# A change to a kernel

A Trainium2 kernel in Tile. Each change is traced through the code before it is run; then its result is given, and at the end why.

## The inputs

From the reference program:

~~~python
D_MODEL = 1024
BATCH = 1
SEQ = 256
DEPTH = 2
A_HEADS = 4
A_HEAD_DIM = 128
D_A = A_HEADS * A_HEAD_DIM
CHUNK = 128
B_GROUPS = 4
D_B = D_MODEL - D_A
B_CONV = 3
D_IN_AB = 2 * D_A + 3 * D_B
D_RNN = D_MODEL
LRU_HEADS = 8
LRU_HEAD_DIM = D_RNN // LRU_HEADS
C_CONV = 4
LRU_C = 8.0
N_GROUPS = 4
EXPERTS_PER_GROUP = 8
N_EXPERTS = N_GROUPS * EXPERTS_PER_GROUP
TOP_K = 2
D_EXPERT = 512
MOE_BLOCK = 128
N_EVEN = (DEPTH + 1) // 2
N_ODD = DEPTH // 2
EPS = 1e-6
POOL_WINDOWS = (2, 4, 8, 16)
POOL_GROUPS = len(POOL_WINDOWS)
POOL_GROUP_DIM = D_MODEL // 8
POOL_DIM = POOL_GROUPS * POOL_GROUP_DIM
POOL_WMAX = max(POOL_WINDOWS)
HEAD_DIM = 64
N_Q_HEADS = D_MODEL // 128
N_KV_HEADS = 2
GQA_GROUP = N_Q_HEADS // N_KV_HEADS
ATTN_DIM = N_Q_HEADS * HEAD_DIM
KV_DIM = N_KV_HEADS * HEAD_DIM
WINDOW = 128
BLOCK = 128
ROPE_THETA = 500000.0
ROT_DIM = HEAD_DIM // 4
N_BRANCHES = 2
IN_DIM = POOL_DIM + ATTN_DIM + 2 * KV_DIM + N_BRANCHES * D_MODEL
D_FF = 2816
def setup_inputs(seed=0):
    out = dict(first_inputs(seed))
    for name, value in second_inputs(seed + 1).items():
        if name != "x":
            out[name + "_2"] = value
    return out
def setup_inputs(seed=0):
    import zlib
    import numpy as np
    out = dict(_drawn_inputs(seed))
    spreads = {}
    factors = {'c_b_a': 8.0,
     'c_b_x': 5.849,
     'moe_b_rg': 4.089,
     'q_norm_2': 8.0,
     'k_norm_2': 8.0,
     'sinks_2': 46.118}
    for name, (base, spread) in spreads.items():
        noise = np.random.default_rng([zlib.crc32(name.encode()), seed]).standard_normal(out[name].shape)
        drawn = base * np.exp(spread * noise) if base else spread * noise
        out[name] = __import__('jax').numpy.asarray(drawn.astype(out[name].dtype))
    for name, factor in factors.items():
        out[name] = (out[name] * factor).astype(out[name].dtype)
    return out
~~~

## The kernel

This version passes the check below. Parts that the changes do not touch are left out, as marked.

~~~python
import math
from contextlib import ExitStack
from itertools import cycle
import numpy as np
import concourse.bass as bass
import concourse.tile as tile
from concourse import mybir
from concourse.bass import ds
from concourse._compat import with_exitstack
F32 = mybir.dt.float32
F32R = mybir.dt.float32r
BF16 = mybir.dt.bfloat16
I32 = mybir.dt.int32
AF = mybir.ActivationFunctionType
OP = mybir.AluOpType
AX = mybir.AxisListType
PSUM = bass.MemoryType.PSUM
D = 1024
T = 256
NB = T // 128
KT = D // 128
NE, NG, EPG = 32, 4, 8
CAP = 64
DE = 512
DFF = 2816
EPS = 1e-6
CH = 2048
NEG = -1.0e30
GELU_C = 0.044715
GELU_S = math.sqrt(2.0 / math.pi)
POOL_WINDOWS = (2, 4, 8, 16)
PADW = 16
SLOTS = {"ring": 5, "kx": 7, "ws": 3, "k8": 6, "s2": 5, "s1": 10}
LRU_ORDER = [(0, 0), (0, 1), (0, 2), (1, 0), (0, 3), (0, 4), (0, 5), (1, 1), (0, 6), (0, 7)] + [(1, j) for j in range(2, 8)]
COLS = {}
ROWS = {}
CONSTS = {}
def _lay(table, items):
    at = 0
    for name, n in items:
        table[name] = (at, n)
        at += n
    return at
N_COLS = _lay(COLS, [("mix0", 8), ("ffn0", 8), ("mix1", 8), ("ffn1", 8)]
              + [(f"{n}{l}", 8) for l in range(2) for n in ("f1_", "mx_", "f2_")]
              + [("a_ln", 4), ("bconv", 12), ("cconv", 32), ("cconvb", 8), ("cba", 8), ("cbx", 8),
                 ("clam", 8), ("pscale0", 4), ("pscale1", 4)])
N_ROWS = _lay(ROWS, [("rb0", 36), ("rb1", 36), ("qk0", 128), ("qk1", 128), ("sink0", 8), ("sink1", 8)])
N_CONSTS = _lay(CONSTS, [("ident", 128), ("mask", 256), ("iota", CAP), ("wg", 4), ("we", 32), ("cos", 16),
                         ("sin", 16), ("inv", 64), ("tri", 128), ("causal", 128)])
N_KEPT = CONSTS["tri"][0]
@with_exitstack
def build(ctx: ExitStack, tc: tile.TileContext, i, out, until=None):
    nc = tc.nc
    V, S, P, G = nc.vector, nc.scalar, nc.tensor, nc.gpsimd
    keep = ctx.enter_context(tc.tile_pool(name="keep", bufs=1))
    pool = ctx.enter_context(tc.tile_pool(name="pool", bufs=1))
    psum = ctx.enter_context(tc.tile_pool(name="psum", bufs=4, space=PSUM))
    ctx.enter_context(tc.manual_schedule())
    def k8(shape, name, dt=F32, tag="k8"):
        return pool.tile(shape, dt, name=name, tag=tag, bufs=SLOTS[tag])
    def s2(shape, name, dt=F32):
        return pool.tile(shape, dt, name=name, tag="s2", bufs=SLOTS["s2"])
    def s1(shape, name, dt=F32):
        return pool.tile(shape, dt, name=name, tag="s1", bufs=SLOTS["s1"])
    def tiny(shape, name, dt=F32, bufs=2):
        return pool.tile(shape, dt, name=name, bufs=bufs)
    def pair_k8(name, shape):
        return tuple(k8(shape, f"{name}{q}", F32R) for q in ("h", "l"))
    X = keep.tile([128, NB, D], F32, name="X")
    colt = keep.tile([128, N_COLS], F32, name="colt")
    cst = keep.tile([128, N_KEPT], F32, name="cst")
    rowt = keep.tile([128, N_ROWS], F32, name="rowt")
# ... lines 74 to 79 left out
    mhalf = keep.tile([128, 20], F32, name="mhalf")
    V.memset(mhalf, -0.5)
    warm = keep.tile([128, 1], F32, name="warm")
    S.activation(warm, mhalf[:, 0:1], AF.Tanh)
    def spread(t, ap, n):
        nc.sync.dma_start(t, bass.AP(tensor=ap.tensor, offset=ap.offset, ap=[[0, 128], [1, n]]))
    def col(name, j=None):
        a, w = COLS[name]
        return colt[:, a:a + w] if j is None else colt[:, a + j:a + j + 1]
    def row(name):
        a, w = ROWS[name]
        return rowt[:, a:a + w]
    def const(name):
        a, w = CONSTS[name]
        return cst[:, a:a + w]
    ident = const("ident")
    ones_b = keep.tile([128, 128], BF16, name="ones_b")
    V.memset(ones_b, 1.0)
    tri_b = keep.tile([128, 128], BF16, name="tri_b")
    def rsqrt(o, v):
        G.tensor_tensor(o, v, mhalf[:, :v.shape[-1]], OP.pow)
    class Stream:
        def __init__(self, ap, tags):
            self.ap, self.tags = ap, tags
            self.at, self.tiles = 0, []
        def ahead(self, n):
            while len(self.tiles) < min(n, self.ap.shape[0]):
                t = k8([128, CH], "wchunk", tag=next(self.tags))
                part = CH if self.tiles else CH // 2
                for c in range(0, CH, part):
                    nc.sync.dma_start(t[:, c:c + part], self.ap[len(self.tiles)][:, c:c + part])
                self.tiles.append(t)
        def units(self, width):
            c, a = divmod(self.at, CH)
            self.ahead(c + 1)
            self.at += width
            return self.tiles[c][:, a:a + width]
    class Pipe:
        def __init__(self):
            self.live, self.done = [], set()
        def add(self, gen):
            self.live.append(gen)
        def step(self):
            live, self.live = self.live, []
            self.live = [g for g in live if next(g, self) is not self] + self.live
        def until(self, *keys):
            while not self.done.issuperset(keys):
                self.step()
        def drain(self):
            while self.live:
                self.step()
            self.done.clear()
    pipe = Pipe()
    class Split:
        def __init__(self, stream):
            self.stream = stream
            self.left = (stream.ap.shape[0] * CH - stream.at) // 1024
            self.q = []
        def start(self, n):
            lo = []
            while len(self.q) < n and self.left:
                self.left -= 1
                w = self.stream.units(1024)
                g = k8([128, 2, 1024], "wsplit", F32R, tag="ws")
                S.activation(g[:, 0, :], w, AF.Copy)
                lo.append((g, w))
                self.q.append((g[:, 0, :], g[:, 1, :]))
            return lo
        def end(self, lo):
            for g, w in lo:
                V.tensor_tensor(g[:, 1, :], w, g[:, 0, :], OP.subtract)
        def fill(self, n):
            self.end(self.start(n))
        def __call__(self, held=0):
            if not self.q:
                self.fill(1)
            g = self.q.pop(0)
            lo = self.start(SLOTS["ws"] - 1 - held)
            pipe.step()
            self.end(lo)
            return g
    def bank(tag):
        return psum.tile([128, 512], F32, name=tag)
    def wst(o, w, x, nk, wcol=0):
        for k in range(nk):
            c = wcol + k * 128
            wh, wl = w[0][:, c:c + 128], w[1][:, c:c + 128]
            xh, xl = x[0][:, k, :], x[1][:, k, :]
            P.matmul(o, wh, xh, start=k == 0, stop=False)
            P.matmul(o, wh, xl, start=False, stop=False)
            P.matmul(o, wl, xh, start=False, stop=k == nk - 1)
    def tst(outs, b, x, k, w, wcols, first, last):
        sl = slice(b * 128, (b + 1) * 128)
        for n, (xi, wi) in enumerate(((0, 0), (0, 1), (1, 0))):
            for o, (c0, c1) in zip(outs, wcols):
                P.matmul(o, x[xi][:, k, sl], w[wi][:, c0:c1], start=first and n == 0, stop=last and n == 2)
    HALVES = ((0, 512), (512, 1024))
    def acc_banks():
        return [[bank("A") for _ in range(2)] for _ in range(NB)]
    class Update:
        def __init__(self, add=lambda b, h: None, late=lambda: None):
            self.add, self.late = add, late
    def acc_update(acc, scale, late):
        def add(b, h):
            xs = X[:, b, h * 512:(h + 1) * 512]
            V.scalar_tensor_tensor(xs, acc[b][h], scale, xs, OP.mult, OP.add)
        return Update(add, late)
    def split_evac(hi, lo, src, scale):
        S.activation(hi, src, AF.Copy, scale=scale)
        V.scalar_tensor_tensor(lo, src, scale, hi, OP.mult, OP.subtract)
    def split_sb(hi, lo, src):
        S.activation(hi, src, AF.Copy)
        V.tensor_tensor(lo, src, hi, OP.subtract)
    def squares(ss, b):
        for h in range(2):
            scr = s2([128, 512], "scr")
            S.activation(scr, X[:, b, h * 512:(h + 1) * 512], AF.Square, scale=D ** -0.5, accum_out=ss[:, h:h + 1])
    def inv_rms(r, ss):
        v = tiny([128, 1], "v")
        V.tensor_scalar(v, ss[:, 0:1], ss[:, 1:2], EPS, OP.add, OP.add)
        rsqrt(r, v)
    def transposed(b, h):
        p = bank("B")
        for k in range(4):
            P.transpose(p[:, k * 128:(k + 1) * 128], X[:, b, (4 * h + k) * 128:(4 * h + k + 1) * 128], ident)
        return p
    def normed(upd, gain, w):
        xt = pair_k8("xt", [128, KT, T])
        rs = tiny([128, NB], "rs")
        ss = tiny([128, NB, 2], "ssb")
        for b in range(NB):
            ps = []
            for h in range(2):
                upd.add(b, h)
                ps.append(transposed(b, h))
            if b == 0:
                upd.late()
            xs = [x[:, :, b * 128:(b + 1) * 128] for x in xt]
            ts = {}
            for n in range(5):
                if n < 4:
                    k = slice(2 * n, 2 * n + 2)
                    ts[n] = s1([128, 2, 128], "xs")
                    V.tensor_tensor(ts[n], ps[n // 2][:, (n % 2) * T:(n % 2 + 1) * T].rearrange("p (k t) -> p k t", k=2),
                                    col(gain)[:, k, None].to_broadcast([128, 2, 128]), OP.mult)
                    S.activation(xs[0][:, k, :], ts[n], AF.Copy)
                if n > 0:
                    k = slice(2 * n - 2, 2 * n)
                    V.tensor_tensor(xs[1][:, k, :], ts[n - 1], xs[0][:, k, :], OP.subtract)
            if b == 1:
                w.fill(2)
            squares(ss[:, b, :], b)
        for b in range(NB):
            inv_rms(rs[:, b:b + 1], ss[:, b, :])
        def over():
            p = bank("B")
            for b in range(NB):
                P.transpose(p[:, b * 128:(b + 1) * 128], rs[:, b:b + 1].to_broadcast([128, 128]), ident)
            r = s1([128, T], "rt")
            S.activation(r, p[:, :T], AF.Copy)
            return r
        return xt, rs, over
    def gelu2(x, n):
        t = (s2 if n > T else s1)([128, n], "gel")
        S.activation(t, x, AF.Square)
        yield
        V.scalar_tensor_tensor(t, t, 1.0 / GELU_C, x, OP.add, OP.mult)
        yield
        S.activation(t, t, AF.Tanh, scale=GELU_S * GELU_C)
        yield
        V.scalar_tensor_tensor(x, t, 1.0, x, OP.add, OP.mult)
    def out_tail(acc, y, gs, ks):
        def mm(n, b):
            tst(acc[b], b, *y(ks[n]), gs[n], HALVES, False, n == 1)
        for n, b in ((0, 0), (1, 0), (0, 1)):
            mm(n, b)
        return lambda: mm(1, 1)
    def out_product(y, w, nk, scale):
        acc = acc_banks()
        for k in range(nk - 2):
            g = w()
            pipe.until(("y", k))
            for b in range(NB):
                tst(acc[b], b, y, k, g, HALVES, k == 0, False)
        gs = [w(), w(1)]
        pipe.until(*[("y", k) for k in range(nk)])
        late = out_tail(acc, lambda k: (y, k), gs, (nk - 2, nk - 1))
        pipe.drain()
        return acc_update(acc, scale, late)
    def v_like(w, banks, xt, cols, per):
        for k in range(0, KT, per):
            g = w()
            for kk in range(per):
                for b in range(NB):
                    tst([banks[b]], b, xt, k + kk, g, ((kk * cols, (kk + 1) * cols),), k + kk == 0, k + kk == KT - 1)
    def mixer_ab(upd):
        st = Stream(i["w_ab"], RING1)
# ... lines 277 to 279 left out
        ws = s2([128, 4, 128], "ws")
# ... lines 281 to 310 left out
        def prepare():
            V.tensor_copy(tri_b, tri[:, 0, :])
            V.tensor_tensor(ws, ws, tri[:, 1:2, :].to_broadcast([128, 4, 128]), OP.mult)
            V.tensor_tensor(rr, rt, rt, OP.mult)
            yield
        def u_work(f, p):
            V.tensor_tensor(u[:, f, :], p[:, :T], rt, OP.mult)
            yield
            yield from gelu2(u[:, f, :], T)
        def gates_work(f, ps):
            gc = s1([128, T], "gc")
            cp = s1([128, T + 2], "cp")
# ... lines 323 to 336 left out
            for b in range(NB):
                P.matmul(q[:, b * 128:(b + 1) * 128], vn[:, b, f * 128:(f + 1) * 128], ws[:, f, :], start=True, stop=True)
            yield
            m = s1([128, T], "mx")
            V.scalar_tensor_tensor(m.rearrange("p (b t) -> p b t", b=NB), q[:, :T].rearrange("p (b t) -> p b t", b=NB),
                                   col("a_ln", f), wsb[:, f:f + 1, :].to_broadcast([128, NB, 128]), OP.mult, OP.add)
            V.scalar_tensor_tensor(m, u[:, f, :], 0.5, m, OP.mult, OP.mult)
            V.tensor_tensor(cv, cv, ps[2][:, :T], OP.mult)
            yield
            for n, src in enumerate((m, cv)):
# ... lines 347 to 356 left out
        for f in range(4):
            ps = []
            for n in range(3):
                p = bank("A" if n == 0 else "B")
                wst(p[:, :T], w(), xt, KT)
                ps.append(p)
                if n == 0:
                    pipe.add(gates_work(f, ps))
            if f == 2:
                pipe.add(lru_consts())
        return out_product(y, w, KT, 1.0)
    def log_sigmoid(ls):
        n = KT
        z, u, a = (tiny([128, n], f"ls{q}", bufs=1) for q in range(3))
        lam = col("clam")
        V.tensor_scalar(z, lam, -1.0, None, OP.mult)
        V.tensor_tensor(z, z, lam, OP.max)
        yield
        S.activation(u, z, AF.Exp, scale=-1.0)
        yield
        V.tensor_scalar(a, u, 2.0, None, OP.add)
# ... lines 378 to 388 left out
    def lru_consts():
        ls = tiny([128, KT], "ls", bufs=1)
        yield from log_sigmoid(ls)
        yield
        V.tensor_scalar(lru[0], ls, 4.0, None, OP.mult)
        V.tensor_scalar(lru[1], ls, -2.0, None, OP.mult)
        V.tensor_scalar(lru[2], col("cba"), 0.5, None, OP.mult)
        V.tensor_scalar(lru[3], col("cbx"), 0.5, None, OP.mult)
    lru = [keep.tile([128, KT], F32, name=f"lru{n}") for n in range(4)]
    def mixer_rglru(upd):
        ls4, lsm2, hba, hbx = lru
        st = Stream(i["w_c"], RING1)
        wax = st.units(CH)
        w = Split(st)
        w.fill(1)
        xt, rs, over = normed(upd, "mix1", w)
        aa, tt, gx, gt = (k8([128, KT, T], n) for n in ("aa", "tt", "gx", "gt"))
        def r_work(j, p):
            xp = s1([128, T + 3], "xp")
            G.memset(xp[:, 0:3], 0.0)
            V.tensor_tensor(xp[:, 3:], p[:, :T], rt, OP.mult)
            xr = s1([128, T], "xr")
            V.tensor_scalar(xr, xp[:, 0:T], col("cconv", j), col("cconvb", j), OP.mult, OP.add)
            for k in (1, 2, 3):
                V.scalar_tensor_tensor(xr, xp[:, k:k + T], col("cconv", 8 * k + j), xr, OP.mult, OP.add)
            yield
            q = bank("A")
            P.matmul(q[:, :T], wax[:, j * 256:j * 256 + 128], xr, start=True, stop=True)
            P.matmul(q[:, T:], wax[:, j * 256 + 128:j * 256 + 256], xr, start=True, stop=True)
            yield
            t, a, g = tt[:, j, :], aa[:, j, :], gx[:, j, :]
            S.activation(t, q[:, :T], AF.Tanh, scale=0.5, bias=hba[:, j:j + 1])
            S.activation(g, q[:, T:], AF.Tanh, scale=0.5, bias=hbx[:, j:j + 1])
            S.activation(a, t, AF.Exp, scale=ls4[:, j:j + 1], bias=ls4[:, j:j + 1])
            S.activation(t, t, AF.Tanh, scale=lsm2[:, j:j + 1], bias=lsm2[:, j:j + 1])
            yield
            V.scalar_tensor_tensor(g, g, 1.0, xr, OP.add, OP.mult)
            G.tensor_scalar(a, a, 1.0, None, OP.add)
            G.tensor_tensor(a, a, t, OP.mult)
            pipe.done.add(("r", j))
            d = s1([128, T], "d")
            G.tensor_scalar(d, a, -1.0, 2.0, OP.mult, OP.add)
            G.tensor_scalar(a, a, -1.0, 1.0, OP.mult, OP.add)
            G.tensor_tensor(g, g, d, OP.mult)
        def g_work(j, p):
            V.tensor_tensor(gt[:, j, :], p[:, :T], rt, OP.mult)
            yield
            yield from gelu2(gt[:, j, :], T)
            pipe.done.add(("g", j))
        def roots():
            while not pipe.done.issuperset(("r", j) for j in range(KT)):
                yield
            for h in range(2):
                S.activation(tt[:, 4 * h:4 * h + 4, :], tt[:, 4 * h:4 * h + 4, :], AF.Sqrt)
            for j in range(KT):
                pipe.add(y_work(j))
                if j % 2:
                    yield
# ... lines 447 to 460 left out
        for part, j in LRU_ORDER:
            p = bank("B")
            wst(p[:, :T], w(), xt, KT)
            if rt is None:
                rt = over()
            pipe.add((g_work if part else r_work)(j, p))
            if (part, j) == (0, KT - 1):
                pipe.add(roots())
        y = pair_k8("xt", [128, KT, T])
        pipe.done.add("y")
        return out_product(y, w, KT, 1.0)
    def moe(l, upd):
        st = Stream(i["w_moe"][l].rearrange("e c p n -> (e c) p n"), RING1)
        xT = k8([128, KT, T], "xT")
        wr = tiny([128, KT, 36], "wr", bufs=1)
        G.dma_start(wr, i["w_r"][l])
        x = pair_k8("x", [128, NB, D])
        Gt = tiny([128, NB, NE], "Gt", bufs=1)
        rk = tiny([128, NB, NE], "rk", bufs=1)
        rn = tiny([128, NB], "rn", bufs=1)
        mc = tiny([128, 1], "mc", I32, bufs=1)
        gain = f"ffn{l}"
        st.ahead(SLOTS["ring"] + SLOTS["kx"])
        gates = route(l, upd, x, xT, wr, Gt, rk, rn, mc)
        def between():
            gates()
            overflow(l, xT, gain, Gt, rk, rn, mc)
        return experts(st, x, gain, Gt, rk, between)
    def route(l, upd, x, xT, wr, Gt, rk, rn, mc):
        def sm(shape, name, dt=F32):
            return tiny(shape, name, dt, bufs=1)
        gain = col(f"ffn{l}")
        L = sm([128, NB, 36], "L")
        def x_lo(b):
            V.scalar_tensor_tensor(x[1][:, b, :], X[:, b, :], rn[:, b:b + 1], x[0][:, b, :], OP.mult, OP.subtract)
        bias = row(f"rb{l}")
        G.tensor_tensor(wr, wr, gain[:, :, None].to_broadcast([128, KT, 36]), OP.mult)
        for b in range(NB):
            sl = slice(b * 128, (b + 1) * 128)
            for h in range(2):
                upd.add(b, h)
                pr = transposed(b, h).rearrange("p (k t) -> p k t", k=4)
                if h:
                    V.tensor_copy(xT[:, 4:8, sl], pr)
                else:
                    S.activation(xT[:, 0:4, sl], pr, AF.Copy)
            if b == 0:
                upd.late()
            ss = tiny([128, 2], "ss")
            squares(ss, b)
            inv_rms(rn[:, b:b + 1], ss)
            p = bank("B")
            for k in range(KT):
                P.matmul(p[:, :36], xT[:, k, sl], wr[:, k, :], start=k == 0, stop=k == KT - 1)
            V.scalar_tensor_tensor(L[:, b, :], p[:, :36], rn[:, b:b + 1], bias, OP.mult, OP.add)
            S.activation(x[0][:, b, :], X[:, b, :], AF.Copy, scale=rn[:, b:b + 1])
            if b == 0:
                x_lo(b)
        def first_max(src, n, wname, m, oh, tmp, red):
            bc = [128, NB, n]
            V.tensor_reduce(m, src, AX.X, OP.max)
            V.tensor_tensor(tmp, src, m[:, :, None].to_broadcast(bc), OP.is_equal)
            V.tensor_tensor(tmp, tmp, const(wname)[:, None, :].to_broadcast(bc), OP.mult)
            V.tensor_reduce(red, tmp, AX.X, OP.max)
            V.tensor_tensor(oh, tmp, red[:, :, None].to_broadcast(bc), OP.is_equal)
        gl = L[:, :, 0:4]
        gm, red = sm([128, NB], "gm"), sm([128, NB], "red")
        ohg, tg = sm([128, NB, 4], "ohg"), sm([128, NB, 4], "tg")
        first_max(gl, 4, "wg", gm, ohg, tg, red)
        V.tensor_scalar(ohg, ohg, -NEG, NEG, OP.mult, OP.add)
        em = sm([128, NB, NE], "em")
        V.tensor_tensor(em.rearrange("p b (g e) -> p b g e", g=NG), L[:, :, 4:36].rearrange("p b (g e) -> p b g e", g=NG),
                        ohg[:, :, :, None].to_broadcast([128, NB, NG, EPG]), OP.add)
        m1, m2 = sm([128, NB], "m1"), sm([128, NB], "m2")
        o1, o2, te = sm([128, NB, NE], "o1"), sm([128, NB, NE], "o2"), sm([128, NB, NE], "te")
        first_max(em, NE, "we", m1, o1, te, red)
        V.scalar_tensor_tensor(em, o1, 4.0 * NEG, em, OP.mult, OP.add)
        first_max(em, NE, "we", m2, o2, te, red)
        A = sm([128, NB, NE], "Ab", BF16)
        V.tensor_tensor(A, o1, o2, OP.add)
        x_lo(1)
        p = bank("B")
        P.matmul(p[:, 0:NE], tri_b, A[:, 0, :], start=True, stop=True)
        P.matmul(p[:, NE:2 * NE], ones_b, A[:, 0, :], start=True, stop=False)
        P.matmul(p[:, NE:2 * NE], tri_b, A[:, 1, :], start=False, stop=True)
        P.matmul(p[:, 2 * NE:3 * NE], ones_b, A[:, 0, :], start=True, stop=False)
        P.matmul(p[:, 2 * NE:3 * NE], ones_b, A[:, 1, :], start=False, stop=True)
        pr = p[:, :2 * NE].rearrange("p (b e) -> p b e", b=NB)
        V.scalar_tensor_tensor(rk, pr, 1.0, A, OP.add, OP.mult)
        V.tensor_scalar(rk, rk, -1.0, None, OP.add)
        mx = sm([128, 1], "mxc")
        V.tensor_reduce(mx, p[:, 2 * NE:3 * NE], AX.X, OP.max)
        V.tensor_copy(mc, mx)
        return lambda: gates(L, gm, m1, m2, o1, o2, te, Gt, sm)
    def gates(L, gm, m1, m2, o1, o2, te, Gt, sm):
        eg = sm([128, NB, 4], "eg")
        V.tensor_tensor(eg, L[:, :, 0:4], gm[:, :, None].to_broadcast([128, NB, 4]), OP.subtract)
        S.activation(eg, eg, AF.Exp)
        gp = sm([128, NB], "gp")
        V.tensor_reduce(gp, eg, AX.X, OP.add)
        V.reciprocal(gp, gp)
        dl, th = sm([128, NB], "dl"), sm([128, NB], "thr")
        V.tensor_tensor(dl, m1, m2, OP.subtract)
        S.activation(th, dl, AF.Tanh, scale=0.5)
        hp, g1, g2 = sm([128, NB], "hp"), sm([128, NB], "g1"), sm([128, NB], "g2")
        V.tensor_scalar(hp, gp, 0.5, None, OP.mult)
        V.tensor_tensor(th, th, hp, OP.mult)
        V.tensor_tensor(g1, hp, th, OP.add)
        V.tensor_tensor(g2, hp, th, OP.subtract)
        bc = [128, NB, NE]
        V.tensor_tensor(Gt, o1, g1[:, :, None].to_broadcast(bc), OP.mult)
        V.tensor_tensor(te, o2, g2[:, :, None].to_broadcast(bc), OP.mult)
        V.tensor_tensor(Gt, Gt, te, OP.add)
    def experts(st, x, gain, Gt, rk, between):
        SG, XG, ST, GC, HT, DN = {}, {}, {}, {}, {}, {}
        NP = NE // 2
        def slots(g):
            s = s2([128, NB, 4, CAP], "slots", F32R)
            for b in range(NB):
                V.tensor_tensor(s[:, b], const("iota")[:, None, :].to_broadcast([128, 4, CAP]),
                                rk[:, b, 4 * g:4 * g + 4, None].to_broadcast([128, 4, CAP]), OP.is_equal)
            SG[g] = s.rearrange("p b e s -> p b (e s)")
            XG[g] = k8([128, KT, T], "xg")
        def gather(g, k0, k1, both=False):
            for k in range(k0, k1, 2):
                p = bank("B")
                for kk in range(2):
                    o = p[:, kk * T:(kk + 1) * T]
                    for h in range(2):
                        for b in range(NB):
                            P.matmul(o, x[h][:, b, (k + kk) * 128:(k + kk + 1) * 128], SG[g][:, b, :],
                                     start=b == 0 and h == 0, stop=b == 1 and h == 1)
                for kk in range(2):
                    src = p[:, kk * T:(kk + 1) * T]
                    if both and kk:
                        V.tensor_scalar(XG[g][:, k + kk, :], src, col(gain, k + kk), None, OP.mult)
                    else:
                        S.activation(XG[g][:, k + kk, :], src, AF.Copy, scale=col(gain, k + kk))
        def slots_T(n):
            g, c = n // 2, (n % 2) * 128
            p = bank("B")
            s = SG[g].bitcast(F32)
            for b in range(NB):
                P.transpose(p[:, b * 128:(b + 1) * 128], s[:, b, c:c + 128], ident)
            for j in range(2):
                for b in range(NB):
                    P.matmul(p[64 * j:64 * j + 64, T:T + 1], s[:, b, c + 64 * j:c + 64 * j + 64],
                             Gt[:, b, 2 * n + j:2 * n + j + 1], start=b == 0, stop=b == NB - 1)
            ST[n] = s1([128, T], "sT", F32R)
            S.activation(ST[n], p[:, :T], AF.Copy)
            GC[n] = tiny([128, 1], "gcol")
            V.tensor_scalar(GC[n], p[:, T:T + 1], 0.5, None, OP.mult)
        def gate_up(n):
            g, c = n // 2, (n % 2) * 128
            pg = [bank("A"), bank("A")]
            for k in range(KT):
                for j in range(2):
                    for h in range(2):
                        P.matmul(pg[h][64 * j:64 * j + 64, :], XG[g][:, k, c + 64 * j:c + 64 * j + 64],
                                 st.units(512), start=k == 0, stop=k == KT - 1)
            t = s2([128, DE], "th")
            S.activation(t, pg[0], AF.Tanh, scale=0.5)
            V.scalar_tensor_tensor(t, t, 1.0, pg[0], OP.add, OP.mult)
            V.tensor_tensor(t, t, pg[1], OP.mult)
            HT[n] = t
        def hid_T(n):
            p = bank("B")
            for k in range(4):
                P.transpose(p[:, k * 128:(k + 1) * 128], HT[n][:, k * 128:(k + 1) * 128], ident)
            hT = s2([128, 4, 128], "hT")
            S.activation(hT[:, 0:2], p[:, 0:256].rearrange("p (k s) -> p k s", k=2), AF.Copy)
            V.tensor_copy(hT[:, 2:4], p[:, 256:512].rearrange("p (k s) -> p k s", k=2))
            HT[n] = hT
        def down(n):
            hT = HT[n]
            pd = [bank("A"), bank("A")]
            for k in range(4):
                for j in range(2):
                    for h in range(2):
                        P.matmul(pd[h][64 * j:64 * j + 64, :], hT[:, k, 64 * j:64 * j + 64], st.units(512),
                                 start=k == 0, stop=k == 3)
            ye = k8([128, 2, D], "ye", F32R)
            y = (ye[:, 0, :], ye[:, 1, :])
            for h in range(2):
                sl = slice(h * 512, (h + 1) * 512)
                split_evac(y[0][:, sl], y[1][:, sl], pd[h], GC[n])
            DN[n] = y
        def scatter(n, tag="B"):
            y = DN[n]
            def add(b, h):
                p = bank(tag)
                sl = slice(h * 512, (h + 1) * 512)
                for q in range(2):
                    P.matmul(p, ST[n][:, b * 128:(b + 1) * 128], y[q][:, sl], start=q == 0, stop=q == 1)
                V.tensor_tensor(X[:, b, sl], X[:, b, sl], p, OP.add)
            return Update(add)
        slots(0)
        gather(0, 0, KT, both=True)
        between()
        for n in range(NP):
            gate_up(n)
            slots_T(n)
            if n:
                upd = scatter(n - 1)
                for b in range(NB):
                    for h in range(2):
                        upd.add(b, h)
            g = n // 2 + 1
            if 2 * g < NP and n % 2 == 0:
                slots(g)
            hid_T(n)
            if 2 * g < NP:
                gather(g, (n % 2) * 4, (n % 2) * 4 + 4)
            down(n)
        return scatter(NP - 1, "A")
    def overflow(l, xT, gain, Gt, rk, rn, mc):
        hT = k8([128, 4, T], "ohT", tag="ws")
        wt = k8([128, KT, 2, 128], "owt", tag="ws")
        wd = k8([128, 4, 512], "owd", tag="ws")
        gov = tiny([128, NB, NE], "gov", bufs=1)
        rr = s1([128, T], "orr")
        gc = tiny([128, NB], "ogc", bufs=1)
        t = s1([128, T], "ot")
        cnt = nc.values_load(mc[0:1, 0:1], min_val=0, max_val=T)
        w = i["w_moe"][l]
        with tc.If(cnt > CAP):
            V.scalar_tensor_tensor(gov, rk, float(CAP), Gt, OP.is_ge, OP.mult)
            pr = bank("B")
            for b in range(NB):
                P.transpose(pr[:, b * 128:(b + 1) * 128], rn[:, b:b + 1].to_broadcast([128, 128]), ident)
            V.tensor_copy(rr, pr[:, :T])
            for k in range(KT):
                V.scalar_tensor_tensor(xT[:, k, :], xT[:, k, :], col(gain, k), rr, OP.mult, OP.mult)
            with tc.For_i(0, NE // 2, 1) as e2:
                for j in range(2):
                    V.tensor_copy(gc, gov[:, :, ds(e2 * 2 + j, 1)].rearrange("p b e -> p (b e)"))
                    V.tensor_scalar(gc, gc, 0.5, None, OP.mult)
                    for f in range(4):
                        for k in range(KT):
                            nc.sync.dma_start(
                                wt[:, k], w[ds(e2, 1), k, :, j * 1024:(j + 1) * 1024]
                                .rearrange("o p (h n) -> p (o h) n", h=2)[:, :, f * 128:(f + 1) * 128])
                        p = bank("B")
                        for h in range(2):
                            for k in range(KT):
                                P.matmul(p[:, h * T:(h + 1) * T], wt[:, k, h, :], xT[:, k, :],
                                         start=k == 0, stop=k == KT - 1)
                        S.activation(t, p[:, :T], AF.Tanh, scale=0.5)
                        V.scalar_tensor_tensor(t, t, 1.0, p[:, :T], OP.add, OP.mult)
                        V.tensor_tensor(hT[:, f, :], t, p[:, T:], OP.mult)
                    for h in range(2):
                        for k in range(4):
                            nc.sync.dma_start(wd[:, k, :], w[ds(e2, 1), 8 + k, :, j * 1024 + h * 512:j * 1024 + (h + 1) * 512]
                                              .rearrange("o p n -> p (o n)"))
                        for b in range(NB):
                            p = bank("A")
                            for k in range(4):
                                P.matmul(p, hT[:, k, b * 128:(b + 1) * 128], wd[:, k, :], start=k == 0, stop=k == 3)
                            xs = X[:, b, h * 512:(h + 1) * 512]
                            V.scalar_tensor_tensor(xs, p, gc[:, b:b + 1], xs, OP.mult, OP.add)
    NF = DFF // 128
    def ffn(w, upd, gain):
        xt, rs, over = normed(upd, gain, w)
        acc = acc_banks()
        hs = {}
        def work(f, ps):
            t, th = s1([128, T], "ft"), s1([128, T], "fth")
            V.tensor_tensor(t, ps[0][:, :T], rt, OP.mult)
            yield
            S.activation(th, t, AF.Tanh, scale=0.5)
            yield
            V.scalar_tensor_tensor(t, th, 1.0, t, OP.add, OP.mult)
            V.tensor_tensor(t, t, ps[1][:, :T], OP.mult)
            V.tensor_tensor(t, t, rt, OP.mult)
            yield
            hs[f] = tuple(s1([128, 1, T], f"fh{q}", F32R) for q in ("h", "l"))
            S.activation(hs[f][0][:, 0, :], t, AF.Copy)
            yield
            V.tensor_tensor(hs[f][1][:, 0, :], t, hs[f][0][:, 0, :], OP.subtract)
            pipe.done.add(("h", f))
        for f in range(NF):
            ps = []
            for n in range(2):
                p = bank("B")
                wst(p[:, :T], w(), xt, KT)
                ps.append(p)
                if f == 0 and n == 0:
                    rt = over()
                if n == 0:
                    pipe.add(work(f, ps))
            if f >= 2:
                g = w()
# ... lines 753 to 756 left out
        pipe.until(("h", NF - 2), ("h", NF - 1))
        late = out_tail(acc, lambda f: (hs[f], 0), gs, (NF - 2, NF - 1))
        pipe.drain()
        return acc_update(acc, 0.25, late)
    def mix(w, upd, l):
# ... lines 762 to 768 left out
        rt = over()
        oTt = k8([128, 2, 4, T], "oT", F32R)
        oT = (oTt[:, 0], oTt[:, 1])
        pipe.add(attention(l, pq, pk, rs, oT))
        ub = [k8([128, 4, PADW + T], f"ub{n}", tag="kx") for n in range(3)]
        for n in range(3):
            G.memset(ub[n][:, :, :PADW], 0.0)
        pyt = k8([128, 2, 4, T], "py", F32R)
        py = (pyt[:, 0], pyt[:, 1])
        tg = [k8([128, KT, T], f"tg{n}", tag="kx") for n in range(2)]
        def up_work(f, p):
            V.tensor_tensor(ub[0][:, f, PADW:], p[:, :T], rt, OP.mult)
# ... lines 781 to 794 left out
        def gate_work(f, p):
            t = tg[f // KT][:, f % KT, :]
            V.tensor_tensor(t, p[:, :T], rt, OP.mult)
            yield
            S.activation(t, t, AF.Tanh, scale=0.5)
            pipe.done.add(("t", f))
# ... lines 801 to 805 left out
        def branch_work(n, f, p):
            t = tg[n][:, f, :]
            V.scalar_tensor_tensor(t, t, 1.0, p, OP.add, OP.mult)
            yield
            if n:
                V.tensor_tensor(t, t, tg[0][:, f, :], OP.add)
                split_sb(m[0][:, f, :], m[1][:, f, :], t)
                pipe.done.add(("y", f))
# ... lines 814 to 826 left out
        def shift_add(o, s, g0, sh):
            G.tensor_tensor(o[:, g0:, full], s[:, g0:, full], s[:, g0:, PADW - sh:PADW - sh + T], OP.add)
# ... lines 829 to 842 left out
    def attention(l, pq, pk, rs, oT):
        NH = 10
# ... lines 845 to 853 left out
        ss = tiny([128, NB * NH], "qss", bufs=1)
# ... lines 855 to 857 left out
        S.activation(sf, qf, AF.Square, scale=0.125)
# ... lines 859 to 914 left out
        for b in range(NB):
# ... lines 916 to 924 left out
            for h in range(8):
                S.activation(scs[b][:, h, :], scs[b][:, h, :], AF.Exp, bias=nm[:, h:h + 1], accum_out=den[:, h:h + 1])
                if h % per == per - 1:
                    yield
# ... lines 929 to 939 left out
        for b in range(NB):
            for kb in range(b + 1):
                t = k8([128, 8, 128], "pT", tag="kx")
                ps = [bank("A"), bank("A")]
                for h4 in range(2):
                    for n in range(4):
                        P.transpose(ps[h4][:, n * 128:(n + 1) * 128], scs[b][:, 4 * h4 + n, kb * 128:(kb + 1) * 128], ident)
                yield
                for h4 in range(2):
                    S.activation(t[:, 4 * h4:4 * h4 + 4, :], ps[h4].rearrange("p (n t) -> p n t", n=4), AF.Copy)
                pT[b, kb] = t
            if b == 0:
                continue
            yield
        for b in range(NB):
# ... lines 955 to 960 left out
            yield
            sl = slice(b * 128, (b + 1) * 128)
            split_sb(oT[0][:, :, sl], oT[1][:, :, sl], p.rearrange("p (n t) -> p n t", n=4))
        pipe.done.add("oT")
    def final_norm(upd):
        gr = k8([128, D], "gr")
        fg = i["fin_g"]
        G.dma_start(gr, bass.AP(tensor=fg.tensor, offset=fg.offset, ap=[[0, 128], [1, D]]))
        def add(b, h):
            if h == 0:
                r = tiny([128, 1], "fr")
                for n in range(2):
                    upd.add(b, n)
                ss = tiny([128, 2], "ss")
                squares(ss, b)
                inv_rms(r, ss)
                add.r = r
            xs = X[:, b, h * 512:(h + 1) * 512]
            V.scalar_tensor_tensor(xs, xs, add.r, gr[:, h * 512:(h + 1) * 512], OP.mult, OP.mult)
        return Update(add, upd.late)
    def finish(upd):
        for b in range(NB):
            for h in range(2):
                upd.add(b, h)
                sl = slice(h * 512, (h + 1) * 512)
                nc.sync.dma_start(out[0, b * 128:(b + 1) * 128, sl], X[:, b, sl])
            if b == 0:
                upd.late()
    RING1, RING2 = cycle(["ring"] * SLOTS["ring"] + ["kx"] * SLOTS["kx"]), cycle(["ring"])
    upd = Update()
    for l in range(2):
        upd = mixer_rglru(upd) if l else mixer_ab(upd)
        if until == f"mixer{l}":
            return finish(upd)
        upd = moe(l, upd)
        if until == f"moe{l}":
            return finish(upd)
    w = Split(Stream(i["w_2"], RING2))
    w.stream.ahead(SLOTS["ring"])
    w.fill(2)
    upd = final_norm(upd)
    if until == "block1":
        return finish(upd)
    for l in range(2):
        for part in ("ffn1", "mix", "ffn2"):
            upd = mix(w, upd, l) if part == "mix" else ffn(w, upd, f"f{part[-1]}_{l}")
            if until == f"{part}{l}":
                return finish(upd)
    finish(upd)
def _c(a):
    return np.ascontiguousarray(a)
def _colv(v):
    return v.reshape(-1, 128).T
def _ftiles(w, k=KT):
    f = w.shape[1] // 128
    return w.reshape(k, 128, f, 128).transpose(1, 2, 0, 3).reshape(128, f, k * 128)
def _krows(w):
    k = w.shape[0] // 128
    return w.reshape(k, 128, -1).transpose(1, 0, 2).reshape(128, -1)
def _chunks(a):
    return _c(a.reshape(128, -1, CH).transpose(1, 0, 2))
def _consts():
    c = np.zeros((128, N_CONSTS), np.float32)
    def put(name, v):
        a, n = CONSTS[name]
        c[:, a:a + n] = v
# ... lines 1027 to 1038 left out
    ang = np.arange(T, dtype=np.float32)[:, None] * inv[None]
    put("cos", np.cos(ang).astype(np.float32).reshape(NB, 128, 8).transpose(1, 0, 2).reshape(128, 16))
    put("sin", np.sin(ang).astype(np.float32).reshape(NB, 128, 8).transpose(1, 0, 2).reshape(128, 16))
    t = np.arange(PADW)
    put("inv", np.concatenate([1.0 / np.minimum(t + 1, w) for w in POOL_WINDOWS])[None])
    return c
def _pack(x, norm_mix_g, norm_ffn_g, norm_final_g, ab_w_in, a_ln_g, a_ws, a_ws_b, b_conv_w, ab_w_out,
          c_w_in, c_conv_w, c_conv_b, c_w_a, c_b_a, c_w_x, c_b_x, c_lambda, c_w_out, moe_w_rg,
          moe_b_rg, moe_w_re, moe_b_re, moe_w_gate, moe_w_up, moe_w_down, ln_ffn1_2, w_ffn1_gu_2,
          w_ffn1_down_2, ln_mix_2, w_in_2, pool_w_2, pool_scale_2, w_pool_branch_2, q_norm_2,
# ... lines 1049 to 1051 left out
    def put(name, v, at=0):
        a = COLS[name][0] + at
        c[:, a:a + v.shape[1]] = v
# ... lines 1055 to 1071 left out
    r["consts"] = _consts()
    r["rows"] = np.concatenate(
        [np.concatenate([moe_b_rg[l], moe_b_re[l]]) for l in range(2)]
        + [np.concatenate([q_norm_2[l], k_norm_2[l]]) for l in range(2)] + [sinks_2[l] for l in range(2)])[None]
    r["wsb"] = _c(a_ws_b[0].reshape(1, -1))
    r["fin_g"] = _c(norm_final_g[None])
    r["ws"] = _c(a_ws[0].transpose(2, 0, 1))
    w = ab_w_in[0]
    u, v, gb, gc, xb = (w[:, n * 512:(n + 1) * 512] for n in range(5))
    cx = np.stack([_ftiles(gc), _ftiles(xb), _ftiles(gb)], axis=2)
    r["w_ab"] = _chunks(np.concatenate([_krows(v), _ftiles(u).reshape(128, -1), cx.reshape(128, -1),
                                        _krows(ab_w_out[0].reshape(2, 4, 128, D).transpose(1, 0, 2, 3).reshape(D, D))], axis=1))
    wi = _ftiles(c_w_in[0])
    wi = np.stack([wi[:, j if part else KT + j] for part, j in LRU_ORDER], axis=1)
    ax = np.stack([c_w_a[0], c_w_x[0]], axis=1).transpose(2, 0, 1, 3).reshape(128, -1)
    r["w_c"] = _chunks(np.concatenate([ax, wi.reshape(128, -1), _krows(c_w_out[0])], axis=1))
    r["w_r"] = _c(np.concatenate([moe_w_rg, moe_w_re], axis=2).reshape(2, KT, 128, 36).transpose(0, 2, 1, 3))
    m = np.empty((2, NE // 2, 12, 128, 2, 2, 512), np.float32)
    m[:, :, :8, :, :, 0] = moe_w_gate.reshape(2, 16, 2, 8, 128, 512).transpose(0, 1, 3, 4, 2, 5)
    m[:, :, :8, :, :, 1] = moe_w_up.reshape(2, 16, 2, 8, 128, 512).transpose(0, 1, 3, 4, 2, 5)
    m[:, :, 8:] = moe_w_down.reshape(2, 16, 2, 4, 128, 2, 512).transpose(0, 1, 3, 4, 2, 5, 6)
    r["w_moe"] = m.reshape(2, NE // 2, 12, 128, CH)
    def ffn_w(gu, dn):
        nf = DFF // 128
        g, uu = _ftiles(gu[:, :DFF]), _ftiles(gu[:, DFF:])
        d = dn.reshape(nf, 128, D).transpose(1, 0, 2)
        parts = []
        for f in range(nf):
            parts += [g[:, f], uu[:, f]]
            if f >= 2:
                parts.append(d[:, f - 2])
        return np.concatenate(parts + [d[:, f] for f in range(nf - 2, nf)], axis=1)
    heads = np.array([0, 4, 1, 5, 2, 6, 3, 7])
    seq = []
    for l in range(2):
        w = w_in_2[l]
        up, q, kv, gl = w[:, :512], w[:, 512:1024], w[:, 1024:1280], w[:, 1280:]
        q = q.reshape(D, 8, 64)[:, heads].reshape(D, 512)
        wa = w_attn_branch_2[l].reshape(8, 64, D)[heads].reshape(512, D)
        br = np.stack([_ftiles(w_pool_branch_2[l], 4), _ftiles(wa, 4)], axis=1)
        seq.append(ffn_w(w_ffn1_gu_2[l], w_ffn1_down_2[l]))
        seq.append(np.concatenate([_krows(q), _krows(kv), _ftiles(up).reshape(128, -1), _ftiles(gl).reshape(128, -1),
                                   br.reshape(128, -1), _krows(w_out_2[l])], axis=1))
        seq.append(ffn_w(w_ffn2_gu_2[l], w_ffn2_down_2[l]))
    r["w_2"] = _chunks(np.concatenate(seq, axis=1))
    r["pool_w"] = _c(pool_w_2.transpose(0, 2, 1, 3))
    return r
def kernel(**inputs):
# ... lines 1120 to 1124 left out
    for n, a in arrays.items():
        feeds[f"in_{n}_dram"] = a
        aps[n] = nc.dram_tensor(f"in_{n}_dram", a.shape, F32, kind="ExternalInput").ap()
    o = nc.dram_tensor("out_0_dram", (1, T, D), F32, kind="ExternalOutput").ap()
# ... lines 1129 to 1133 left out
~~~

## The check

Each version is built for the chip and then run in the instruction-level simulator with its race detector on. The run must end, and the outputs must be finite and agree with the reference within bounds. A version can fail by a data race, a semaphore race, a deadlock, NaN or inf, wrong values, a read of memory that it has not written, or a refusal by the build. The simulator fills memory that was never written with NaN and refuses most reads of bytes that still belong to an earlier tile. Tile gives a tile its slot at its first write; tiles of one tag take their slots in the order in which the code first writes them, while other ready work may be reordered; a deadlock over slots is found when the kernel is built. The race detector takes semaphore waits and drains, with what follows from them, as order. Queue order serves between TensorE's matmuls and transposes, except in the row-tile case below; on another engine it does not order a compute instruction's write after an earlier compute instruction's read, whatever the distance. It also counts as data races, when nothing orders them, two engines on one PSUM bank and 32-partition quadrant, reads included; two matmuls from different row tiles of one tiling mode into one bank and quadrant; and two Pool instructions in which different Q7 cores both read or both write the same 16 partitions, the cores being counted from each operand's start partition. A wait on an engine's compute instruction covers its earlier compute instructions. Most reads of SBUF or PSUM bytes last written under another tensor's name are refused, padding included.

## Change 1, to the kernel above

~~~diff
--- before.py
+++ after.py
@@ -30,6 +30,7 @@
 GELU_S = math.sqrt(2.0 / math.pi)
 POOL_WINDOWS = (2, 4, 8, 16)
 PADW = 16
+RING_MOE = 15
 SLOTS = {"ring": 5, "kx": 7, "ws": 3, "k8": 6, "s2": 5, "s1": 10}
 LRU_ORDER = [(0, 0), (0, 1), (0, 2), (1, 0), (0, 3), (0, 4), (0, 5), (1, 1), (0, 6), (0, 7)] + [(1, j) for j in range(2, 8)]
 COLS = {}
@@ -398,9 +399,10 @@
     def mixer_rglru(upd):
         ls4, lsm2, hba, hbx = lru
         st = Stream(i["w_c"], RING1)
-        wax = st.units(CH)
+        st.ahead(1)
+        wax = Stream(i["w_ax"], RING1).units(CH)
+        st.ahead(SLOTS["ring"])
         w = Split(st)
-        w.fill(1)
         xt, rs, over = normed(upd, "mix1", w)
         aa, tt, gx, gt = (k8([128, KT, T], n) for n in ("aa", "tt", "gx", "gt"))
         def r_work(j, p):
@@ -422,10 +424,10 @@
             S.activation(a, t, AF.Exp, scale=ls4[:, j:j + 1], bias=ls4[:, j:j + 1])
             S.activation(t, t, AF.Tanh, scale=lsm2[:, j:j + 1], bias=lsm2[:, j:j + 1])
             yield
-            V.scalar_tensor_tensor(g, g, 1.0, xr, OP.add, OP.mult)
-            G.tensor_scalar(a, a, 1.0, None, OP.add)
-            G.tensor_tensor(a, a, t, OP.mult)
+            V.scalar_tensor_tensor(a, a, 1.0, t, OP.add, OP.mult)
             pipe.done.add(("r", j))
+            G.tensor_scalar(g, g, 1.0, None, OP.add)
+            G.tensor_tensor(g, g, xr, OP.mult)
             d = s1([128, T], "d")
             G.tensor_scalar(d, a, -1.0, 2.0, OP.mult, OP.add)
             G.tensor_scalar(a, a, -1.0, 1.0, OP.mult, OP.add)
@@ -470,7 +472,7 @@
         pipe.done.add("y")
         return out_product(y, w, KT, 1.0)
     def moe(l, upd):
-        st = Stream(i["w_moe"][l].rearrange("e c p n -> (e c) p n"), RING1)
+        st = Stream(i["w_moe"][l].rearrange("e c p n -> (e c) p n"), cycle(["ring"] * SLOTS["ring"] + ["kx"] * SLOTS["kx"] + ["ws"] * SLOTS["ws"]))
         xT = k8([128, KT, T], "xT")
         wr = tiny([128, KT, 36], "wr", bufs=1)
         G.dma_start(wr, i["w_r"][l])
@@ -481,41 +483,41 @@
         mc = tiny([128, 1], "mc", I32, bufs=1)
         gain = f"ffn{l}"
         st.ahead(SLOTS["ring"] + SLOTS["kx"])
-        gates = route(l, upd, x, xT, wr, Gt, rk, rn, mc)
-        def between():
-            gates()
-            overflow(l, xT, gain, Gt, rk, rn, mc)
-        return experts(st, x, gain, Gt, rk, between)
-    def route(l, upd, x, xT, wr, Gt, rk, rn, mc):
+        gates = route(l, st, upd, x, xT, wr, Gt, rk, rn, mc)
+        return experts(st, x, gain, Gt, rk, gates, lambda: overflow(l, xT, gain, Gt, rk, rn, mc))
+    def route(l, st, upd, x, xT, wr, Gt, rk, rn, mc):
         def sm(shape, name, dt=F32):
             return tiny(shape, name, dt, bufs=1)
         gain = col(f"ffn{l}")
         L = sm([128, NB, 36], "L")
-        def x_lo(b):
-            V.scalar_tensor_tensor(x[1][:, b, :], X[:, b, :], rn[:, b:b + 1], x[0][:, b, :], OP.mult, OP.subtract)
         bias = row(f"rb{l}")
+        t = k8([128, NB, D], "t")
+        ss = tiny([128, NB, 2], "ssb")
+        lg = []
         G.tensor_tensor(wr, wr, gain[:, :, None].to_broadcast([128, KT, 36]), OP.mult)
         for b in range(NB):
             sl = slice(b * 128, (b + 1) * 128)
+            ps = []
             for h in range(2):
                 upd.add(b, h)
-                pr = transposed(b, h).rearrange("p (k t) -> p k t", k=4)
-                if h:
-                    V.tensor_copy(xT[:, 4:8, sl], pr)
-                else:
-                    S.activation(xT[:, 0:4, sl], pr, AF.Copy)
+                ps.append(transposed(b, h).rearrange("p (k t) -> p k t", k=4))
+            S.activation(xT[:, 0:4, sl], ps[0], AF.Copy)
+            V.tensor_copy(xT[:, 4:8, sl], ps[1])
             if b == 0:
                 upd.late()
-            ss = tiny([128, 2], "ss")
-            squares(ss, b)
-            inv_rms(rn[:, b:b + 1], ss)
+                st.ahead(RING_MOE)
+            squares(ss[:, b, :], b)
             p = bank("B")
+            lg.append(p)
             for k in range(KT):
                 P.matmul(p[:, :36], xT[:, k, sl], wr[:, k, :], start=k == 0, stop=k == KT - 1)
-            V.scalar_tensor_tensor(L[:, b, :], p[:, :36], rn[:, b:b + 1], bias, OP.mult, OP.add)
+        for b in range(NB):
+            inv_rms(rn[:, b:b + 1], ss[:, b, :])
+        for b in range(NB):
+            V.scalar_tensor_tensor(L[:, b, :], lg[b][:, :36], rn[:, b:b + 1], bias, OP.mult, OP.add)
             S.activation(x[0][:, b, :], X[:, b, :], AF.Copy, scale=rn[:, b:b + 1])
-            if b == 0:
-                x_lo(b)
+            S.activation(t[:, b, :], X[:, b, :], AF.Copy, scale=rn[:, b:b + 1])
+            G.tensor_tensor(x[1][:, b, :], t[:, b, :], x[0][:, b, :], OP.subtract)
         def first_max(src, n, wname, m, oh, tmp, red):
             bc = [128, NB, n]
             V.tensor_reduce(m, src, AX.X, OP.max)
@@ -538,7 +540,6 @@
         first_max(em, NE, "we", m2, o2, te, red)
         A = sm([128, NB, NE], "Ab", BF16)
         V.tensor_tensor(A, o1, o2, OP.add)
-        x_lo(1)
         p = bank("B")
         P.matmul(p[:, 0:NE], tri_b, A[:, 0, :], start=True, stop=True)
         P.matmul(p[:, NE:2 * NE], ones_b, A[:, 0, :], start=True, stop=False)
@@ -571,7 +572,7 @@
         V.tensor_tensor(Gt, o1, g1[:, :, None].to_broadcast(bc), OP.mult)
         V.tensor_tensor(te, o2, g2[:, :, None].to_broadcast(bc), OP.mult)
         V.tensor_tensor(Gt, Gt, te, OP.add)
-    def experts(st, x, gain, Gt, rk, between):
+    def experts(st, x, gain, Gt, rk, gates, overflow):
         SG, XG, ST, GC, HT, DN = {}, {}, {}, {}, {}, {}
         NP = NE // 2
         def slots(g):
@@ -618,6 +619,9 @@
                     for h in range(2):
                         P.matmul(pg[h][64 * j:64 * j + 64, :], XG[g][:, k, c + 64 * j:c + 64 * j + 64],
                                  st.units(512), start=k == 0, stop=k == KT - 1)
+            if n == 0:
+                st.ahead(RING_MOE + KT)
+                overflow()
             t = s2([128, DE], "th")
             S.activation(t, pg[0], AF.Tanh, scale=0.5)
             V.scalar_tensor_tensor(t, t, 1.0, pg[0], OP.add, OP.mult)
@@ -656,7 +660,7 @@
             return Update(add)
         slots(0)
         gather(0, 0, KT, both=True)
-        between()
+        gates()
         for n in range(NP):
             gate_up(n)
             slots_T(n)
@@ -674,9 +678,10 @@
             down(n)
         return scatter(NP - 1, "A")
     def overflow(l, xT, gain, Gt, rk, rn, mc):
-        hT = k8([128, 4, T], "ohT", tag="ws")
-        wt = k8([128, KT, 2, 128], "owt", tag="ws")
-        wd = k8([128, 4, 512], "owd", tag="ws")
+        hT = k8([128, 4, T], "ohT")
+        wo = k8([128, CH], "ow")
+        wt = wo.rearrange("p (k h n) -> p k h n", k=KT, h=2)
+        wd = wo.rearrange("p (k n) -> p k n", k=4)
         gov = tiny([128, NB, NE], "gov", bufs=1)
         rr = s1([128, T], "orr")
         gc = tiny([128, NB], "ogc", bufs=1)
@@ -986,7 +991,8 @@
                 nc.sync.dma_start(out[0, b * 128:(b + 1) * 128, sl], X[:, b, sl])
             if b == 0:
                 upd.late()
-    RING1, RING2 = cycle(["ring"] * SLOTS["ring"] + ["kx"] * SLOTS["kx"]), cycle(["ring"])
+    RING1 = cycle(["ring"] * SLOTS["ring"] + ["kx"] * SLOTS["kx"])
+    RING2 = cycle(["ring"])
     upd = Update()
     for l in range(2):
         upd = mixer_rglru(upd) if l else mixer_ab(upd)
@@ -1084,7 +1090,8 @@
     wi = _ftiles(c_w_in[0])
     wi = np.stack([wi[:, j if part else KT + j] for part, j in LRU_ORDER], axis=1)
     ax = np.stack([c_w_a[0], c_w_x[0]], axis=1).transpose(2, 0, 1, 3).reshape(128, -1)
-    r["w_c"] = _chunks(np.concatenate([ax, wi.reshape(128, -1), _krows(c_w_out[0])], axis=1))
+    r["w_ax"] = _chunks(ax)
+    r["w_c"] = _chunks(np.concatenate([wi.reshape(128, -1), _krows(c_w_out[0])], axis=1))
     r["w_r"] = _c(np.concatenate([moe_w_rg, moe_w_re], axis=2).reshape(2, KT, 128, 36).transpose(0, 2, 1, 3))
     m = np.empty((2, NE // 2, 12, 128, 2, 2, 512), np.float32)
     m[:, :, :8, :, :, 0] = moe_w_gate.reshape(2, 16, 2, 8, 128, 512).transpose(0, 1, 3, 4, 2, 5)
~~~

### Trace

1. Hunks in order.
- `RING_MOE = 15`, a constant.
- `mixer_rglru`: `wax` comes from its own stream `w_ax`; `st.ahead(5)`; `w.fill(1)` removed. Tags ring, kx, ws.
- `r_work`: `(a+1)*t` moves to VectorE, `(g+1)*xr` to GpSimd.
- `moe`: a private tag cycle of 5 ring, 7 kx, 3 ws.
- `route`: new k8 tile `t`, `ss` under tag `ssb`, logit banks held in `lg`, `st.ahead(15)`, `x[1]` written by GpSimd, `x_lo` removed.
- `gate_up`: `st.ahead(23)` and `overflow()` inside n == 0, after the matmuls into `pg`.
- `overflow`: `hT` and one shared `wo` move from ws to k8.
- `RING1` line split; `_pack` separates `w_ax`.

2. Streams in `mixer_rglru`. `ax` is 8×2×128 = 2048 columns, one chunk; `w_c` is 16384 + 8192 columns, 12 chunks. `Split.left` = 12×2048/1024 = 24, which meets 16 `wst` calls plus 8 in `out_product`. Is `q` empty at first use? `normed` runs `w.fill(2)` at b == 1, before any `w()`. In this mixer `wax` takes the second tag drawn from `RING1`; 13 tiles go round a cycle of 12, so the tile coming round to the place of `wax` would be the 14th, which this mixer never draws. The feed loop `for n, a in arrays.items()` declares `w_ax`.

3. `r_work`. Values: `a` = (a+1)·t and `g` = (g+1)·xr·d as before. `roots` overwrites `tt` with Sqrt after `("r", j)`; the last read of `t` is the VectorE line just above `pipe.done.add`, so the order is kept. GpSimd operands `g`, `xr`, `d`, `a` are all SBUF fp32 starting at partition 0, so each core keeps its 16 partitions. `y_work` is left out.

4. Weight chunks in `moe`. Chunks 12 to 14 take ws. Those slots hold the mixer's `wsplit` tiles, the last read by `mm(1, 1)` in `upd.late()`; `st.ahead(RING_MOE)` stands directly after it. For l = 1 the previous update is again `out_product`, same order. `st.ahead(23)` needs the slots of chunks 0 to 7: `gate_up(0)` consumes 8×2×2×512 = 16384 columns, chunks 0 to 7, in the matmuls above that line. Chunks 15 to 19 take ring (freed by 0 to 4), 20 to 22 take kx (freed by 5 to 7). Chunk 23 reuses chunk 8's slot and is first asked for in `down(1)`. The slots are free when wanted.

5. PSUM tag B in `route`, 4 slots. b = 0: two transposes (slots 1, 2), `lg[0]` (3). b = 1: transposes take the fourth and a freed one, `lg[1]` another freed one. Live at most `lg[0]` plus three, within 4. Each transposed bank has one reader engine: `ps[0]` ScalarE, `ps[1]` VectorE. `lg[b][:, :36]` is written by its own group with `start=k == 0`.

6. `x[1]`. `G.tensor_tensor(x[1][:, b, :], t[:, b, :], x[0][:, b, :], OP.subtract)`: all SBUF; `t` is written by the ScalarE line above. The value is X·rn − hi, as before up to one rounding. Output and one input are float32r on GpSimd; whether GpSimd compute accepts float32r, the Trainium skill does not say. This stays open as a possible refusal.

7. Tag k8, 6 slots. In `route`: `xT`, `xh`, `xl`, `t`, and the mixer's `y` pair until `upd.add`/`late`: `xT` plus the pair is 3 during the loop; afterwards 4. In `overflow`: `xT`, `xh`, `xl` (needed by later gathers), `XG[0]` (needed by `gate_up(1)`), `hT`, `wo`: exactly 6, `t` having been released after the GpSimd subtract. It fits with nothing spare. `hT` is 4 KiB and `wo` 8 KiB per partition, within the 8 KiB slot.

8. `wo` aliasing. `wt` (8×2×128) and `wd` (4×512) are views of one tile under one name. `wd` DMAs follow the `wt` matmul reads of f = 3, and the next j overwrites after the `wd` matmuls; both are overlapping accesses of one tile, which Tile tracks and guards with semaphores.

9. PSUM tag A at the new call site. `pg = [bank("A"), bank("A")]` are written before `overflow()` and read after it by `S.activation(t, pg[0], AF.Tanh, ...)`. They hold 2 of 4 slots across the `tc.If`. Inside the loop body `p = bank("A")` is traced for j, h, b: 8 tiles, each read by `V.scalar_tensor_tensor(xs, p, gc[:, b:b + 1], xs, ...)` immediately after its four matmuls. Does the block need a slot that only later code frees? Each tile is released before the second next is written, so two slots serve; no tile inside waits on the readers of `pg`. Tag B: `pr` and 8 `p` tiles, with the gather banks already evacuated. Previously all four A slots were free here, so this is the tightest new condition, closed by that immediate read.

10. Accumulation bits. `pg` groups are complete (`stop=k == KT - 1`) before the block, and the block's `start=True` matmuls go to other tiles, hence other banks. The Trainium skill's "PSUM — Partial Sum Buffer" says `first_mm` clears bits only in the bank of its output and never data, so `pg` survives.

11. Order of inputs to `overflow`. `Gt` is written by `gates()`, called before the n loop; `rk`, `rn`, `mc` by `route`. `xT` is scaled inside the block and read nowhere after. `X` is updated inside the block; its readers for `x[0]` and `t` precede, and `scatter(0)` adds at n = 1, after it. DMAs of chunks 15 to 22 are issued on `nc.sync` before the block and read after it, in ring and kx slots, which the block does not use; had `hT` and `wo` stayed in ws, chunks 12 to 14 would have blocked them. With the group bias scaled by 4.089, a count above 64 may occur, so the block may execute; steps 7 to 10 cover that.

12. `ssb`: `tiny([128, NB, 2], "ssb")`, bufs 2, same shape as in `normed`. Both `ss[:, b, :]` columns are written by `squares` before `inv_rms`. Removing `x_lo` drops only waits on `X`, `rn`, `x[0]`, which the new lines carry.

13. Weighing. No fault follows from the printed lines. Possible ones, in order met: a build refusal of float32r on GpSimd (step 6), then a slot deadlock at the exactly full k8 tag or the half-held A tag (steps 7, 9). The riskiest new access is the k8 slot for `wo`, closed by `t`'s last read in `G.tensor_tensor(x[1]...)` lying before `slots(0)`. The forecast is a pass.

Verdict before the run: it passes the check (chance of passing: 66 in 100).

### Result

The version deadlocked.

~~~text
DeadlockException: Deadlock detected!
Tile A_1452 (needed by I-1308, BassTileConditionalBlock from kernel.py::691) is waiting for a slot of tag 'A' (without tag= or offset=, a tile's tag is its name) of pool 'psum' (bufs=4); only 2 of that tag's slots are held (by A_1238, A_1239), but this control-flow block can't start until as many are free as its body uses.
If the tiles on a line above must be live at the same time, raise bufs= for their tag or give some of them another tag.
  line 1136, in kernel: with tile.TileContext(nc) as tc:
~~~

## Trying a fix

The conditional block, I-1308, asks for an A slot (A_1452) while A_1238 and A_1239 hold two of four. Those two are `pg` of `gate_up(0)`: `overflow()` now stands between their matmuls and `S.activation(t, pg[0], ...)` and the multiply by `pg[1]`. The body writes eight A tiles, two `j` by two `h` by two `b`, so its slot need exceeds the two left. Step 9 reasoned that prompt reads inside let two slots serve, but the message says that the block can't start until as many slots are free as its body uses. `pg` cannot be released, since its readers follow the block. The faulty line is the placed `overflow()`. A repair must release both banks first; moving the call past their reads does so, keeps `st.ahead(RING_MOE + KT)` ahead of it, and needs no narrower body.

~~~diff
--- before.py
+++ after.py
@@ -622,5 +622,4 @@
             if n == 0:
                 st.ahead(RING_MOE + KT)
-                overflow()
             t = s2([128, DE], "th")
             S.activation(t, pg[0], AF.Tanh, scale=0.5)
@@ -628,4 +627,6 @@
             V.tensor_tensor(t, t, pg[1], OP.mult)
             HT[n] = t
+            if n == 0:
+                overflow()
         def hid_T(n):
             p = bank("B")
~~~

At the moved call both `pg` banks have been read, so all four A slots can be free; the B banks of `route` and `gather` are evacuated too. The product in `HT[0]` holds only an s2 slot, which the block does not use. k8 stays exactly full with `xT`, the `x` pair, `XG[0]`, `hT` and `wo`, so a second slot fault is possible. GpSimd's float32r subtract and the later mixer are still untested by the run. A pass is likelier than not. Chance of passing: 80 in 100.

The patched version passed the check.

The pass confirms that the slot wait is gone and that k8, though exactly full, suffices; the patched version was not run on a chip. The patch cures the fault for the check. It gives up only starting the block before the reads of `pg`, and keeps `st.ahead(RING_MOE + KT)` in front. The cause's "must release both banks first" is too strong: a body needing at most two A slots would also serve.

## Why change 1 failed

The deciding rule comes from the message: a control-flow block cannot start until as many slots are free as its body uses. The readers of `pg` stand after the block in the code. The deadlock shows that they were not placed ahead of it, and nothing from outside can run within the block, which is scheduled as one unit. So the block waited for slots that only code behind it would free. In the earlier kernel the call ran from `between()`, before `gate_up(0)`, with no A tile live.

On a chip. The build stops while the instructions are being ordered, so no program exists and nothing reaches a chip.

The trace in hindsight. Step 9 found the place and closed it wrongly: "Each tile is released before the second next is written, so two slots serve; no tile inside waits on the readers of `pg`." It assumed that a `tc.If` body draws slots one tile at a time like straight-line code. The step itself noted that all four had been free before. That should have stayed open, ranked first.

Step 7 counted k8 as the rule asks, both tiles of the body beside the four held across it; it held, with two tiles for two free slots. Step 13's "No fault follows from the printed lines" and its forecast of a pass are false for the same reason. It listed the half-held A tag among the possible deadlocks, but named `wo` the riskiest access, and the fault lay in tag A. Step 11's claim that steps 7 to 10 cover the block falls with step 9. Step 6's float32r refusal did not occur: the patched version keeps that GpSimd line, which settles nothing about the chip. Step 4's "first asked for in `down(1)`" is right: `down(1)` reads chunks 20 to 23.

To carry over. When a call containing `tc.If` or `tc.For_i` moves between the write and the read of a pool tile, count for each tag the slots held across the block. Check that the body's use of that tag fits the free slots on entry. Slots are reused inside a body, but prompt reads do not show that it can start with only one or two free. Here a body with eight A tiles, each read at once, could not start with two slots free and could with four.
